# Start-up loading of the constant table and gains, the table's column order, and the semaphore list

A Trainium2 kernel in raw Bass, reviewed for correctness before it was run.

## The reference

~~~python
import math
import jax, jax.numpy as jnp
from jax import lax
import numpy as np
D_MODEL = 1024
BATCH = 1
SEQ = 512
DEPTH = 2
DEC_BATCH = 1
DEC_SEQ = 512
PAST_LEN = 128
MLA_HEADS = 8
MLA_NOPE = 64
MLA_ROPE = 32
MLA_V = 64
Q_LORA = 256
KV_LORA = 128
ROPE_THETA = 10000.0
Q_BLOCK = 128
GDN_HEADS = 8
GDN_DK = 64
GDN_DV = 64
CONV_WIDTH = 3
CHUNK = 64
D_FF = -(-8 * D_MODEL // (3 * 256)) * 256
NORM_EPS = 1e-6
MIX_WIDTH = MLA_HEADS * MLA_V + GDN_HEADS * GDN_DV
QKV_CH = GDN_HEADS * (2 * GDN_DK + GDN_DV)
IN_SPLITS = (Q_LORA, KV_LORA, MLA_ROPE, QKV_CH, GDN_HEADS * GDN_DV, 2 * GDN_HEADS, 2 * GDN_HEADS)
IN_COLS = sum(IN_SPLITS)
IN_SPLIT_POINTS = tuple(int(v) for v in np.cumsum(IN_SPLITS)[:-1])
kernel_name = "hymba_mla_gdn_bidir_encoder"
def rms_norm(x, g):
    xf = x.astype(jnp.float32)
    y = xf * lax.rsqrt(jnp.mean(xf * xf, axis=-1, keepdims=True) + NORM_EPS)
    return (y * g.astype(jnp.float32)).astype(x.dtype)
def l2_normalize(x):
    xf = x.astype(jnp.float32)
    return xf * lax.rsqrt(jnp.sum(xf * xf, axis=-1, keepdims=True) + NORM_EPS)
def rope_tables(seq):
    pos = jnp.arange(seq, dtype=jnp.float32)
    inv = ROPE_THETA ** (-jnp.arange(0, MLA_ROPE, 2, dtype=jnp.float32) / MLA_ROPE)
    ang = pos[:, None] * inv[None, :]
    return jnp.cos(ang), jnp.sin(ang)
def apply_rope(x, cos, sin):
    c = cos[None, :, None, :].astype(x.dtype)
    s = sin[None, :, None, :].astype(x.dtype)
    x1, x2 = x[..., : MLA_ROPE // 2], x[..., MLA_ROPE // 2:]
    return jnp.concatenate([x1 * c - x2 * s, x2 * c + x1 * s], axis=-1)
def mla_mixer(q_lat, kv_lat, k_rope, q_norm, w_q_up, kv_norm, w_kv_up, cos, sin):
    B, S, _ = q_lat.shape
    q = (rms_norm(q_lat, q_norm) @ w_q_up).reshape(B, S, MLA_HEADS, MLA_NOPE + MLA_ROPE)
    q = jnp.concatenate([q[..., :MLA_NOPE], apply_rope(q[..., MLA_NOPE:], cos, sin)], axis=-1)
    kv = (rms_norm(kv_lat, kv_norm) @ w_kv_up).reshape(B, S, MLA_HEADS, MLA_NOPE + MLA_V)
    k_nope, v = kv[..., :MLA_NOPE], kv[..., MLA_NOPE:]
    k_pe = apply_rope(k_rope[:, :, None, :], cos, sin)
    k = jnp.concatenate([k_nope, jnp.broadcast_to(k_pe, (B, S, MLA_HEADS, MLA_ROPE))], axis=-1)
    scale = (MLA_NOPE + MLA_ROPE) ** -0.5
    nb = S // Q_BLOCK
    qb = jnp.moveaxis(q.reshape(B, nb, Q_BLOCK, MLA_HEADS, MLA_NOPE + MLA_ROPE), 1, 0)
    def attend(q_blk):
        s = jnp.einsum('bqhd,bkhd->bhqk', q_blk, k).astype(jnp.float32) * scale
        p = jax.nn.softmax(s, axis=-1).astype(v.dtype)
        return jnp.einsum('bhqk,bkhv->bqhv', p, v)
    o = lax.map(attend, qb)
    return jnp.moveaxis(o, 0, 1).reshape(B, S, MLA_HEADS * MLA_V)
def depthwise_conv_centred(x, w):
    C = x.shape[-1]
    return lax.conv_general_dilated(
        x, w[:, None, :].astype(x.dtype), window_strides=(1,),
        padding=[(CONV_WIDTH // 2, CONV_WIDTH // 2)],
        dimension_numbers=('NWC', 'WIO', 'NWC'), feature_group_count=C)
def gated_delta_chunked(q, k, v, g, beta):
    B, S, H, DK = q.shape
    DV = v.shape[-1]
    n = S // CHUNK
    def to_chunks(t):
        t = jnp.moveaxis(t.astype(jnp.float32), 2, 1)
        return t.reshape((B, H, n, CHUNK) + t.shape[3:])
    q = to_chunks(q) * (DK ** -0.5)
    k = to_chunks(k)
    v = to_chunks(v)
    g = to_chunks(g)
    beta = to_chunks(beta)
    gc = jnp.cumsum(g, axis=-1)
    idx = jnp.arange(CHUNK)
    incl = idx[:, None] >= idx[None, :]
    strict = idx[:, None] > idx[None, :]
    decay = jnp.exp(jnp.where(incl, gc[..., :, None] - gc[..., None, :], -jnp.inf))
    kb = k * beta[..., None]
    m = jnp.where(strict, jnp.einsum('bhnid,bhnjd->bhnij', kb, k) * decay, 0.0)
    rhs = jnp.concatenate([v * beta[..., None], kb * jnp.exp(gc)[..., None]], axis=-1)
    sol = lax.linalg.triangular_solve(m, rhs, left_side=True, lower=True, unit_diagonal=True)
    u, w = sol[..., :DV], sol[..., DV:]
    attn = jnp.einsum('bhnid,bhnjd->bhnij', q, k) * decay
    qg = q * jnp.exp(gc)[..., None]
    kg = k * jnp.exp(gc[..., -1:] - gc)[..., None]
    g_last = jnp.exp(gc[..., -1])
    xs = tuple(jnp.moveaxis(t, 2, 0) for t in (qg, kg, u, w, attn, g_last))
    def step(state, inp):
        qg_c, kg_c, u_c, w_c, attn_c, gl_c = inp
        v_new = u_c - jnp.einsum('bhcd,bhdv->bhcv', w_c, state)
        o = jnp.einsum('bhcd,bhdv->bhcv', qg_c, state) + jnp.einsum('bhij,bhjv->bhiv', attn_c, v_new)
        state = state * gl_c[..., None, None] + jnp.einsum('bhcd,bhcv->bhdv', kg_c, v_new)
        return state, o
    _, o = lax.scan(step, jnp.zeros((B, H, DK, DV), jnp.float32), xs)
    o = jnp.moveaxis(o, 0, 2).reshape(B, H, S, DV)
    return jnp.moveaxis(o, 1, 2)
def gdn_mixer(qkv, z, a, b, conv_w, a_log, dt_bias, gdn_norm):
    B, S, _ = qkv.shape
    qkv = jax.nn.silu(depthwise_conv_centred(qkv, conv_w))
    qd = GDN_HEADS * GDN_DK
    q = l2_normalize(qkv[..., :qd].reshape(B, S, GDN_HEADS, GDN_DK))
    k = l2_normalize(qkv[..., qd:2 * qd].reshape(B, S, GDN_HEADS, GDN_DK))
    v = qkv[..., 2 * qd:].reshape(B, S, GDN_HEADS, GDN_DV)
    a = a.astype(jnp.float32).reshape(B, S, 2, GDN_HEADS)
    b = b.astype(jnp.float32).reshape(B, S, 2, GDN_HEADS)
    g = -jnp.exp(a_log.astype(jnp.float32)) * jax.nn.softplus(a + dt_bias.astype(jnp.float32))
    beta = jax.nn.sigmoid(b)
    o_fwd = gated_delta_chunked(q, k, v, g[:, :, 0], beta[:, :, 0])
    flip = lambda t: jnp.flip(t, axis=1)
    o_bwd = flip(gated_delta_chunked(flip(q), flip(k), flip(v), flip(g[:, :, 1]), flip(beta[:, :, 1])))
    o = (o_fwd + o_bwd).astype(qkv.dtype)
    o = rms_norm(o, gdn_norm) * jax.nn.silu(z.reshape(B, S, GDN_HEADS, GDN_DV))
    return o.reshape(B, S, GDN_HEADS * GDN_DV)
def trunk(x, norm_attn, w_in, q_norm, w_q_up, kv_norm, w_kv_up, conv_w, a_log, dt_bias,
          gdn_norm, w_out, norm_ffn, w_gate, w_up, w_down, norm_final):
    cos, sin = rope_tables(x.shape[1])
    for l in range(DEPTH):
        h = rms_norm(x, norm_attn[l]) @ w_in[l]
        q_lat, kv_lat, k_rope, qkv, z, a, b = jnp.split(h, IN_SPLIT_POINTS, axis=-1)
        y_mla = mla_mixer(q_lat, kv_lat, k_rope, q_norm[l], w_q_up[l], kv_norm[l], w_kv_up[l], cos, sin)
        y_gdn = gdn_mixer(qkv, z, a, b, conv_w[l], a_log[l], dt_bias[l], gdn_norm[l])
        x = x + jnp.concatenate([y_mla, y_gdn], axis=-1) @ w_out[l]
        hn = rms_norm(x, norm_ffn[l])
        x = x + (jax.nn.silu(hn @ w_gate[l]) * (hn @ w_up[l])) @ w_down[l]
    return rms_norm(x, norm_final)
def setup_inputs(seed: int = 0) -> dict:
    key = jax.random.key(seed)
    ks = jax.random.split(key, 20)
    f32 = jnp.float32
    def w(k, shape, fan_in):
        return jax.random.normal(k, shape, f32) * (fan_in ** -0.5)
    def gain(k, shape):
        return 1.0 + 0.02 * jax.random.normal(k, shape, f32)
    dt = jnp.exp(jax.random.uniform(ks[12], (DEPTH, 2, GDN_HEADS), f32, math.log(1e-3), math.log(1e-1)))
    return {
        "x_prompt": jax.random.normal(ks[0], (BATCH, SEQ, D_MODEL), f32),
        "x_sample": jax.random.normal(ks[1], (DEC_BATCH, DEC_SEQ, D_MODEL), f32),
        "norm_attn": gain(ks[2], (DEPTH, D_MODEL)),
        "w_in": w(ks[3], (DEPTH, D_MODEL, IN_COLS), D_MODEL),
        "q_norm": gain(ks[4], (DEPTH, Q_LORA)),
        "w_q_up": w(ks[5], (DEPTH, Q_LORA, MLA_HEADS * (MLA_NOPE + MLA_ROPE)), Q_LORA),
        "kv_norm": gain(ks[6], (DEPTH, KV_LORA)),
        "w_kv_up": w(ks[7], (DEPTH, KV_LORA, MLA_HEADS * (MLA_NOPE + MLA_V)), KV_LORA),
        "conv_w": w(ks[8], (DEPTH, CONV_WIDTH, QKV_CH), CONV_WIDTH),
        "a_log": jnp.log(jax.random.uniform(ks[9], (DEPTH, 2, GDN_HEADS), f32, 1.0, 16.0)),
        "dt_bias": dt + jnp.log(-jnp.expm1(-dt)),
        "gdn_norm": gain(ks[10], (DEPTH, GDN_DV)),
        "w_out": w(ks[11], (DEPTH, MIX_WIDTH, D_MODEL), MIX_WIDTH),
        "norm_ffn": gain(ks[13], (DEPTH, D_MODEL)),
        "w_gate": w(ks[14], (DEPTH, D_MODEL, D_FF), D_MODEL),
        "w_up": w(ks[15], (DEPTH, D_MODEL, D_FF), D_MODEL),
        "w_down": w(ks[16], (DEPTH, D_FF, D_MODEL), D_FF),
        "norm_final": gain(ks[17], (D_MODEL,)),
    }
def reference(x_prompt, x_sample, norm_attn, w_in, q_norm, w_q_up, kv_norm, w_kv_up, conv_w,
              a_log, dt_bias, gdn_norm, w_out, norm_ffn, w_gate, w_up, w_down, norm_final):
    y_prompt = trunk(x_prompt, norm_attn, w_in, q_norm, w_q_up, kv_norm, w_kv_up, conv_w, a_log,
                     dt_bias, gdn_norm, w_out, norm_ffn, w_gate, w_up, w_down, norm_final)
    y_sample = trunk(x_sample, norm_attn, w_in, q_norm, w_q_up, kv_norm, w_kv_up, conv_w, a_log,
                     dt_bias, gdn_norm, w_out, norm_ffn, w_gate, w_up, w_down, norm_final)
    return (y_prompt, y_sample)
_drawn_inputs = setup_inputs
def setup_inputs(seed=0):
    import zlib
    import numpy as np
    out = dict(_drawn_inputs(seed))
    spreads = {}
    factors = {'q_norm': 8.0, 'kv_norm': 8.0, 'gdn_norm': 3.859, 'norm_ffn': 2.701, 'norm_final': 2.867}
    for name, (base, spread) in spreads.items():
        noise = np.random.default_rng([zlib.crc32(name.encode()), seed]).standard_normal(out[name].shape)
        drawn = base * np.exp(spread * noise) if base else spread * noise
        out[name] = __import__('jax').numpy.asarray(drawn.astype(out[name].dtype))
    for name, factor in factors.items():
        out[name] = (out[name] * factor).astype(out[name].dtype)
    return out
~~~

## The kernel before

This version passed the check below.

Parts that the change does not touch are left out, as marked.

~~~python
from contextlib import ExitStack
import numpy as np
import concourse.bass as bass
from concourse import mybir
F32 = mybir.dt.float32
F32R = mybir.dt.float32r
ALU = mybir.AluOpType
ACT = mybir.ActivationFunctionType
AX_X = mybir.AxisListType.X
P = 128
D = 1024
KD = D // P
S = 512
NSEQ = 2
DEPTH = 2
HEADS = 8
NOPE, ROPE, DV = 64, 32, 64
QK = NOPE + ROPE
Q_LORA, KV_LORA = 256, 128
FF = 2816
NF = FF // P
EPS = 1e-6
ATT_SCALE = float(QK) ** -0.5
CH = 64
NCH = S // CH
PAIRS = HEADS // 2
SW = PAIRS * CH
BD = PAIRS * P
LEVELS = 6
DOWN_K = (8, 7, 7)
W_IN, W_Q, W_KV, W_OUT, W_GU, W_DOWN = 20, 2, 2, KD, 2 * NF, 3 * KD
B_Q = W_IN
B_KV = B_Q + W_Q
B_OUT = B_KV + W_KV
B_GU = B_OUT + W_OUT
B_DOWN = B_GU + W_GU
BLOCKS = B_DOWN + W_DOWN
BW = KD * P
T_Q = W_IN
T_KN = T_Q + HEADS
T_V = T_KN + HEADS
T_OUT = T_V + S // P
T_GU = T_OUT + KD
T_DOWN = T_GU + 2 * NF
TILES = T_DOWN + KD
L_LAT, L_Y, L_FFN, L_A = KD, KD + 3, KD + 7, 2 * KD + 7
SPLITS = L_A + NF
TMPS = L_A
N_FFN, SUMS = 1, 2
Q_FFN, SQUARES = KD, 2 * KD
PT_QLAT, PT_KVLAT, PT_MISC, PT_Q, PT_K, PT_V, PT_Z = 0, 2, 3, 4, 8, 12, 16
LAT_SQ_AT, LAT_SUM_AT = 6, 10
ROW_B = 32
C_NF, C_QN, C_KVN, C_CONV, C_DT, C_ALOG, C_GN = 0, 8, 10, 11, 47, 48, 49
NPAR = 50
def constants():
    t = np.arange(CH)
    cols, at = [], {}
    def add(name, m):
        full = np.zeros((P, m.shape[1]), np.float32)
        full[:m.shape[0]] = m
        at[name] = (sum(c.shape[1] for c in cols), m.shape[1])
        cols.append(full)
    def two(m):
        return np.kron(np.eye(2), m)
    le, ge = t[:, None] <= t[None, :], t[:, None] >= t[None, :]
    gt, lt = t[:, None] > t[None, :], t[:, None] < t[None, :]
    add("ones", np.ones((P, P)))
    add("eps", np.full((P, 1), EPS))
    add("ones_pair", two(np.ones((CH, CH))))
    add("eye", np.eye(P))
    add("after0", two(gt))
    add("after1", two(lt))
    add("upto0", np.tile(le, (2, 1)))
    add("upto1", np.tile(ge, (2, 1)))
    add("eye_pair", np.tile(np.eye(CH), (2, 1)))
    for d in range(2):
        for l in range(LEVELS):
            s = 1 << l
            j, i = t[:, None], t[None, :]
            if d:
# ... lines 82 to 87 left out
            for q in range(PAIRS):
                m[d * HEADS + 2 * q + p, d * PAIRS + q] = 1
                m[ROW_B + d * HEADS + 2 * q + p, 8 + d * PAIRS + q] = 1
        add(f"pick{p}", m)
    pos = np.arange(S, dtype=np.float32)
    inv = np.float32(10000.0) ** (-np.arange(0, ROPE, 2, dtype=np.float32) / np.float32(ROPE))
    ang = pos[:, None] * inv[None, :].astype(np.float32)
    cos, sin = np.cos(ang).T, np.sin(ang).T
    rope = np.zeros((P, S))
    rope[64:96] = np.concatenate([cos, cos])
    rope[96:128] = np.concatenate([-sin, sin])
    add("rope", rope)
    return np.concatenate(cols, 1).astype(np.float32), at
def build(nc, xT, w_in, w_q, w_kv, w_out, w_gu, w_down, par, gains, const, out):
    _, at = constants()
    with ExitStack() as ctx:
        base = 17536
        total = (229344 - base) // 4
        pos = 0
        def take(name, shape, dt=F32):
            nonlocal pos
            n = int(np.prod(shape[1:]))
            assert pos + n <= total, (name, pos + n, total)
            t = nc.alloc_sbuf_tensor_at(name, shape, dt, offset=base + 4 * pos)
            pos += (n + 7) // 8 * 8
            return t
        X = take("X", [P, NSEQ, KD, S])
# ... lines 115 to 120 left out
        C = take("C", [P, const.shape[1]])
        PAR = take("PAR", [P, NPAR])
        GAIN = take("GAIN", [P, DEPTH + 1, KD])
        NEGA = take("NEGA", [P, 1])
# ... lines 125 to 129 left out
        PRJ = take("PRJ", [P, W_IN, S])
        O = PRJ[:, 0:4, :]
# ... lines 132 to 135 left out
        LAT = take("LAT", [P, 5, S])
        pos = here
        KH = take("KH", [QK, HEADS, S])
        QH = take("QH", [QK, HEADS, S])
        V = take("V", [P, S // P, HEADS * DV])
        VS = take("VS", [P, 2, S // P, DV])
        here, pos = pos, h_at + PAIRS * S
        RT = take("RT", [P, 2, S])
        pos = here
        pos = work
        PEXP = take("PEXP", [P, 2, S])
        PT = take("PT", [P, S // P, S])
        pos = work
        GT = take("GT", [P, NCH, 16])
        G = take("G", [P, S])
# ... lines 151 to 179 left out
        SG = take("SG", [P, 2, S])
# ... lines 181 to 189 left out
        def spread(ap, n, w=CH):
            return ap.unsqueeze(2).to_broadcast([P, n, w])
        def each(ap, n=PAIRS, w=CH):
            return ap.unsqueeze(1).to_broadcast([P, n, w])
        def tile_of(t, i, rows=slice(0, P)):
            return t[rows, bass.ds(i, 1), :].rearrange("p o t -> p (o t)")
        def x_tile(s, k):
            return X[:, bass.ds(s, 1), k, :].rearrange("p o t -> p (o t)")
        bank = [ctx.enter_context(nc.psum_tensor(f"bank{i}", [P, S], F32)) for i in range(8)]
        ss_bank = bank[7]
        def sem(name):
            return ctx.enter_context(nc.semaphore(name))
        norm_const_loaded, const_loaded, par_loaded = sem("norm_const_loaded"), sem("const_loaded"), sem("par_loaded")
        x_loaded = [sem("x_loaded0"), sem("x_loaded1")]
        out_written = [sem("out_written0"), sem("out_written1")]
        w_loaded = [sem("w_loaded0"), sem("w_loaded1")]
        w_hi, w_lo, down_part = sem("w_hi_ready"), sem("w_lo_ready"), sem("down_part_used")
        sq_ready, sq_used, ln_ready, rstd_ready = (
            sem("sq_ready"), sem("sq_used"), sem("ln_ready"), sem("rstd_ready"))
        tmp_ready, hi_ready, lo_ready = sem("tmp_ready"), sem("hi_ready"), sem("lo_ready")
        tile_ready = sem("tile_ready")
        tile_free = [sem("tile_free0"), sem("tile_free1")]
        conv_step, silu_ready = sem("conv_step"), sem("silu_ready")
        krope_parts, krope_ready = sem("krope_parts"), sem("krope_ready")
        qrope_parts, qrope_ready, qnope_ready = sem("qrope_parts"), sem("qrope_ready"), sem("qnope_ready")
# ... lines 215 to 218 left out
        pt_psum, pt_ready, yhi_ready, ylo_ready = (
            sem("pt_psum_ready"), sem("pt_ready"), sem("yhi_ready"),
            sem("ylo_ready"))
        pv_done = [sem("pv_done_even"), sem("pv_done_odd")]
        g_zero, gate_step, decay_step = sem("g_zero"), sem("gate_step"), sem("decay_step")
        gt_psum, gt_ready, l2_ready, o_zero = sem("gt_psum_ready"), sem("gt_ready"), sem("l2_ready"), sem("o_zero")
        lat_sq, lat_sum, lat_ln, lat_rstd = sem("lat_sq_ready"), sem("lat_sum_ready"), sem("lat_ln"), sem("lat_rstd_ready")
        head_sq, head_sum, head_ln, head_rstd = (
            sem("head_sq_ready"), sem("head_sum_ready"), sem("head_ln"), sem("head_rstd_ready"))
        gated_step, fin_ready = sem("gated_step"), sem("fin_ready")
        idle = {str(x.engine): sem(f"idle_{i}") for i, x in enumerate((nc.tensor, nc.vector, nc.scalar, nc.gpsimd))}
        per_dir = ("staged kv_staged decay_rhs decay_psum beta_psum decay_exp cols_exp dtm db kbe_qg kk_psum "
                   "mt_at nat_psum kg_ready bv_ready masked b1_psum y_psum y_ready z_psum zt_psum t_ready tt_ready ks_psum r_ready vn_psum "
                   "vn_ready su_psum o_psum scaled state_new o_added").split()
        gs = [{n: sem(f"{n}{d}") for n in per_dir} for d in range(2)]
        B = [bank[0:3] + bank[6:7], bank[3:6] + bank[7:8]]
        def wait_x(e, it, half):
            for b in range(2):
                e.wait_ge(tile_free[b], it * (TILES // 2) + (half * (T_GU // 2) + 1))
        def wait_tile_out(e, it, t):
            e.wait_ge(tile_free[t % 2], it * (TILES // 2) + (t // 2 + 2))
        def alone(e):
            e.sem_inc(idle[str(e.engine)], 1)
        block = ctx.enter_context(nc.Block())
        @block.sync
        def _(e):
            for s_, n in ((lo_ready, 2), (w_lo, 2), (sq_used, 2), (tile_free[0], 1), (tile_free[1], 1),
                          (ln_ready, 1), (ylo_ready, 1), (pv_done[0], 1), (pv_done[1], 1), (down_part, 1), (gs[0]["o_added"], 1), (gs[1]["o_added"], 1)):
                e.sem_inc(s_, n)
            e.dma_start(C[:, 0:P + 1], const[:, 0:P + 1]).then_inc(norm_const_loaded, 16)
            e.dma_start(GAIN[:, :, :], gains).then_inc(norm_const_loaded, 16)
            e.dma_start(X[:, 0, :, :], xT[0].rearrange("k p t -> p k t")).then_inc(x_loaded[0], 16)
            e.dma_start(C[:, P + 1:], const[:, P + 1:]).then_inc(const_loaded, 16)
            with e.Fori(0, DEPTH) as L, e.Fori(0, NSEQ) as s:
                it = L * NSEQ + s
                def load(b, slot, src, width):
                    e.wait_ge(w_lo, it * BLOCKS + (b + 1))
                    e.dma_start(Wraw[:, slot, 0:width], src).then_inc(w_loaded[slot], 16)
                def load_pair(i, b0, n, w, width):
                    for j in range(2):
                        load(i + (b0 + j), j, w[bass.ds(L * n + i + j, 1), :, :].rearrange("o p n -> p (o n)"), width)
                def loads(b0, n, w, width, first=0):
                    with e.Fori(first, n // 2) as half:
                        load_pair(half * 2, b0, n, w, width)
                load_pair(0, 0, W_IN, w_in, BW)
                wait_x(e, it, 0)
                e.dma_start(PAR[:, :], par[bass.ds(L, 1), :, :].rearrange("o p n -> p (o n)")).then_inc(par_loaded, 16)
                loads(0, W_IN, w_in, BW, 1)
                loads(B_Q, W_Q, w_q, BW)
# ... lines 268 to 275 left out
                            src = w_down[bass.ds(L * KD + j + jj, 1), :, at_k * P:(at_k + nk) * P]
                            load(j * 3 + (B_DOWN + 3 * jj + r), (3 * jj + r) % 2,
                                 src.rearrange("o p n -> p (o n)"), nk * P)
                            at_k += nk
            for s in range(NSEQ):
                for k in range(KD):
                    e.wait_ge(fin_ready, s * KD + k + 1)
                    e.dma_start(out[s, k], tmp[:, k % 2, :]).then_inc(out_written[k % 2], 16)
            for slot in range(2):
                e.wait_ge(out_written[slot], 16 * NSEQ * KD // 2)
        @block.scalar
        def _(e):
            e.wait_ge(norm_const_loaded, 32)
            e.wait_ge(x_loaded[0], 16)
            def square(inp, q0, k):
                e.wait_ge(sq_used, q0 + (k + 1 + (k == 0)))
                alone(e)
                e.activation(sq[:, k % 2, :], inp, ACT.Square).then_inc(sq_ready, 1)
            def root(n0, n, q0, k, width):
                e.wait_ge(sq_used, q0 + (k + 2))
                e.activation(rstd[:, :], ss_bank[:, :], ACT.Ln, scale=1.0 / width, bias=c("eps"))\
                    .then_inc(ln_ready, 1)
                e.wait_ge(ln_ready, n0 + (n + 2))
                e.activation(rstd[:, :], rstd[:, :], ACT.Exp, scale=-0.5).then_inc(rstd_ready, 1)
            def split_attn(m, k):
                e.wait_ge(tmp_ready, m + (k + 1))
                e.activation(H_hi[:, k, :], tmp[:, k % 2, :], ACT.Copy).then_inc(hi_ready, 1)
            for k in range(KD):
                square(X[:, 0, k, :], 0, k)
            root(0, 0, 0, KD, D)
            e.dma_start(X[:, 1, :, :], xT[1].rearrange("k p t -> p k t")).then_inc(x_loaded[1], 16)
            for k in range(KD):
                split_attn(0, k)
            e.wait_ge(const_loaded, 16)
            with e.Fori(0, DEPTH) as L, e.Fori(0, NSEQ) as s:
                it = e.snap(L * NSEQ + s)
                n0, q0, l0, m0 = it * SUMS, it * SQUARES, it * SPLITS, it * TMPS
                b0, t0 = it * BLOCKS, it * TILES
                def split_w(b, slot, width, used):
                    e.wait_ge(w_loaded[slot], b0 * 8 + ((b - slot) * 8 + 16))
                    if used is not None:
                        e.wait_ge(used[0], used[1])
                    e.activation(Whi[:, slot, 0:width], Wraw[:, slot, 0:width], ACT.Copy).then_inc(w_hi, 1)
                def after_tile(t):
                    return tile_ready, t0 + (t + 1)
                def split_tmp(l, dst):
# ... lines 322 to 362 left out
                def outputs_high(hp):
                    e.wait_ge(pv_done[1], it * PAIRS + hp + 2)
                    alone(e)
                    e.activation(tile_of(H_hi, hp), bank[6][:, :], ACT.Copy).then_inc(yhi_ready, 1)
                def attend(hp, first):
                    for odd in range(2):
                        h4 = (it * HEADS + hp * 2 + odd) * 4
# ... lines 370 to 389 left out
                for b in range(2):
                    split_w(B_OUT + b, b, BW, None)
                e.wait_ge(par_loaded, it * 16 + 16)
                e.wait_ge(g_zero, it + 1)
                e.activation(G2[0:16, 0, :], PRJ[0:16, PT_MISC, :], ACT.Abs, bias=PAR[0:16, C_DT:C_DT + 1])\
# ... lines 395 to 479 left out
                for d in range(2):
                    g, q = gdn[d], gs[d]
                    e.wait_ge(q["o_added"], it * NCH + 1)
                    e.wait_ge(q["state_new"], it * (NCH + 1) + 1)
                    alone(e)
                    stage_cols(d, 0)
# ... lines 486 to 496 left out
                with e.Fori(0, W_OUT // 2) as half:
# ... lines 498 to 500 left out
                    for j in range(2):
                        e.wait_ge(tile_free[j], it * (TILES // 2) + (half + (T_OUT // 2 + 2)))
                        e.wait_ge(sq_used, q0 + i + (Q_FFN + j + 1))
                        alone(e)
                        xt = X[:, bass.ds(s, 1), bass.ds(i + j, 1), :].rearrange("p o k t -> p (o k t)")
                        e.activation(sq[:, j, :], xt, ACT.Square).then_inc(sq_ready, 1)
                root(n0, N_FFN, q0, Q_FFN + KD, D)
                for k in range(KD):
                    split_tmp(L_FFN + k, H_hi[:, k, :])
                def gate_up(f, last):
                    for j in range(2):
                        fj = f + j
# ... lines 513 to 547 left out
                            for k in range(2) if j == 1 else range(2, KD):
                                square(x_tile(1 - s, k), q0 + SQUARES, k)
                            if j == 2:
                                root(n0 + SUMS, 0, q0 + SQUARES, KD, D)
            wait_x(e, DEPTH * NSEQ, 0)
            q0 = DEPTH * NSEQ * SQUARES + KD
            for k in range(KD):
                square(X[:, 1, k, :], q0, k)
            e.wait_ge(fin_ready, KD)
            root(DEPTH * NSEQ * SUMS, 1, q0, KD, D)
        @block.gpsimd
        def _(e):
            e.wait_ge(norm_const_loaded, 32)
            def low_attn(l, k):
                e.wait_ge(hi_ready, l + (k + 1))
                e.tensor_tensor(H_lo[:, k, :], tmp[:, k % 2, :], H_hi[:, k, :].bitcast(F32), ALU.subtract)\
                    .then_inc(lo_ready, 1)
            for k in range(KD):
                low_attn(0, k)
            e.wait_ge(const_loaded, 16)
            with e.Fori(0, DEPTH) as L, e.Fori(0, NSEQ) as s:
                it = e.snap(L * NSEQ + s)
                l0, b0, t0 = it * SPLITS, it * BLOCKS, it * TILES
                def low_w(b, slot, width):
                    e.wait_ge(w_hi, b0 + (b + 1))
                    e.tensor_tensor(Wlo[:, slot, 0:width], Wraw[:, slot, 0:width],
                                    Whi[:, slot, 0:width].bitcast(F32), ALU.subtract).then_inc(w_lo, 1)
                def low_tmp(l, parity, dst, hi):
                    e.wait_ge(hi_ready, l0 + (l + 1))
                    e.tensor_tensor(dst, tmp[:, parity, :], hi.bitcast(F32), ALU.subtract).then_inc(lo_ready, 1)
                for b in range(2):
                    low_w(b, b, BW)
# ... lines 580 to 592 left out
                alone(e)
                def stage_pair(hp, first):
                    for odd in range(2):
                        e.wait_ge(pv_done[odd], it * PAIRS + hp + 1)
# ... lines 597 to 616 left out
                for d in range(2):
                    for n in ("kc", "vc", "st"):
                        ms = e.memset(gdn[d][n][:, :], 0.0)
                    ms.then_inc(gs[d]["state_new"], 1)
                def decay_rhs(st):
                    for d in range(2):
# ... lines 623 to 626 left out
                        e.tensor_tensor(pairs(g["rr"][:, SW:]), spread(g["col"][:, 4:8], PAIRS),
                                        each(c("eye_pair")), ALU.mult).then_inc(q["decay_rhs"], 1)
                def step(n, last):
                    st = e.snap(it * NCH + n)
                    for l in range(LEVELS):
                        for d in range(2):
                            g, q = gdn[d], gs[d]
                            if l == 0:
                                e.wait_ge(q["mt_at"], st * 2 + 1)
                            elif l == 2:
                                e.wait_ge(q["tt_ready"], st * 6 + 1)
                            elif l > 2:
                                e.wait_ge(q["y_psum"], st * 5 + (l - 2))
                            join = c(f"join{d}{l}").rearrange("p (h t) -> p h t", h=2).unsqueeze(1)
                            e.tensor_tensor(halves(g["ml"][:, l % 2, :]), twice(g["mt"]),
                                            join.to_broadcast([P, PAIRS, 2, CH]), ALU.mult).then_inc(q["masked"], 1)
                    for d in range(2):
                        g, q = gdn[d], gs[d]
                        e.wait_ge(q["cols_exp"], st + 1)
                        e.wait_ge(q["state_new"], st + it + 1)
                        e.wait_ge(q["kbe_qg"], st * 2 + 2)
                        e.wait_ge(q["masked"], st * 6 + 6)
                        e.tensor_tensor(pairs(g["ssc"][:, :]), pairs(g["st"][:, :]),
                                        spread(g["col"][:, 8:12], PAIRS, P), ALU.mult).then_inc(q["scaled"], 1)
                    if not last:
                        decay_rhs(st + 1)
# ... lines 653 to 662 left out
                for k in range(KD):
                    low_tmp(L_FFN + k, (L_FFN + k) % 2, H_lo[:, k, :], H_hi[:, k, :])
                def gate_up(f, last):
                    for j in range(2):
                        for m in range(2):
# ... lines 668 to 673 left out
                with e.Fori(0, NF // 2 - 1) as half:
                    f = half * 2
                    gate_up(f, False)
                gate_up(NF - 2, True)
                for j in range(KD):
                    for r in range(3):
                        if j or r == 2:
                            low_w(3 * j + (B_DOWN + r), (3 * j + r) % 2, DOWN_K[r] * P)
                        if r < 2 and 3 <= j < 7:
                            low_attn(l0 + SPLITS, 2 * (j - 3) + r)
        @block.vector
        def _(e):
            e.wait_ge(norm_const_loaded, 32)
            e.wait_ge(x_loaded[0], 16)
            def normalise_attn(inp, gain, n, l, k):
                e.wait_ge(rstd_ready, n + 1)
                e.wait_ge(lo_ready, l + (k + 1 + (k == 0)))
                alone(e)
                e.scalar_tensor_tensor(tmp[:, k % 2, :], inp, gain, rstd[:, :], ALU.mult, ALU.mult)\
                    .then_inc(tmp_ready, 1)
            for k in range(KD):
                normalise_attn(X[:, 0, k, :], GAIN[:, 0, k:k + 1], 0, 0, k)
            e.wait_ge(const_loaded, 16)
            with e.Fori(0, DEPTH) as L, e.Fori(0, NSEQ) as s:
                it = e.snap(L * NSEQ + s)
                n0, l0, t0 = it * SUMS, it * SPLITS, it * TILES
                def tmp_free(l):
                    e.wait_ge(lo_ready, l0 + (l + 1 + (isinstance(l, int) and l == 0)))
                def normalise(inp, gain, n, l, scale=None):
                    if scale is None:
                        scale = rstd[:, :]
                        e.wait_ge(rstd_ready, n0 + (n + 1))
                    tmp_free(l)
                    e.scalar_tensor_tensor(tmp[:, l % 2, :], inp, gain, scale, ALU.mult, ALU.mult)\
                        .then_inc(tmp_ready, 1)
                e.wait_ge(par_loaded, it * 16 + 16)
                for t in range(PT_Z):
                    e.wait_ge(tile_ready, t0 + (t + 1))
# ... lines 712 to 734 left out
                e.wait_ge(krope_parts, it * 3 + 2)
                e.tensor_tensor(r0, r0, r1, ALU.add).then_inc(krope_parts, 1)
                r0, r1 = sq[64:96, 0, :], sq[64:96, 1, :]
                for h in range(HEADS):
# ... lines 739 to 746 left out
                    wait_tile_out(e, it, t)
                    e.tensor_tensor(QH[64:96, h, :], r0, r1, ALU.add).then_inc(qrope_ready, 1)
                for h in range(HEADS):
                    t = T_KN + h
# ... lines 751 to 760 left out
                def bias(h4, j):
                    e.wait_ge(max_ready, h4 + (j + 1))
                    j = j % 4
                    e.tensor_scalar(stat[:, j, 1:2], stat[:, j, 0:1], -ATT_SCALE, None, ALU.mult)\
                        .then_inc(bias_ready, 1)
                def attend(hp, first, last):
                    for odd in range(2):
                        h4 = (it * HEADS + hp * 2 + odd) * 4
# ... lines 769 to 819 left out
                def step(n, last):
# ... lines 821 to 854 left out
                    for l in range(1, LEVELS):
                        for d in range(2):
# ... lines 857 to 862 left out
                            e.wait_ge(q["zt_psum"], st * 5 + l)
                            e.wait_ge(q["tt_ready"], st * 6 + l)
                            e.tensor_tensor(g["TT"][:, :], g["TT"][:, :], B[d][2][:, :], ALU.subtract)\
                                .then_inc(q["tt_ready"], 1)
                    for d in range(2):
                        g, q = gdn[d], gs[d]
                        e.wait_ge(q["ks_psum"], st + 1)
                        e.wait_ge(q["bv_ready"], st + 1)
                        e.tensor_tensor(g["r"][:, :], g["bv"][:, :], B[d][0][:, :], ALU.subtract)\
                            .then_inc(q["r_ready"], 1)
                    if not last:
                        decays(st + 1)
                    for d in range(2):
                        g, q = gdn[d], gs[d]
                        e.wait_ge(q["o_psum"], st + 1)
                        e.wait_ge(q["scaled"], st + 1)
                        e.tensor_tensor(g["st"][:, :], g["ssc"][:, :], B[d][2][:, :], ALU.add)\
                            .then_inc(q["state_new"], 1)
                        e.wait_ge(gs[1 - d]["o_added"], st + (1 + d))
                        alone(e)
                        oc = O[:, :, bass.ds(chunk[d] * CH, CH)]
                        e.tensor_tensor(oc, oc, pairs(B[d][0][:, 0:SW]), ALU.add).then_inc(q["o_added"], 1)
                decays(it * NCH)
                e.wait_ge(o_zero, it + 1)
# ... lines 887 to 890 left out
                for d in range(2):
                    e.wait_ge(gs[d]["o_added"], it * NCH + NCH + 1)
                alone(e)
                for t in range(4):
# ... lines 895 to 906 left out
                def residual(t, b, k):
                    e.wait_ge(tile_ready, t0 + t + 1)
                    xt = X[:, bass.ds(s, 1), bass.ds(k, 1), :].rearrange("p o k t -> p (o k t)")
                    e.tensor_tensor(xt, xt, bank[b][:, :], ALU.add).then_inc(tile_free[b], 1)
                with e.Fori(0, KD // 2) as half:
                    i = half * 2
# ... lines 913 to 933 left out
            for s in range(NSEQ):
                for k in range(KD):
                    n = s * KD + k
                    e.wait_ge(rstd_ready, DEPTH * NSEQ * SUMS + s + 1)
                    if n == 0:
                        e.wait_ge(lo_ready, DEPTH * NSEQ * SPLITS + KD + 2)
                    if n >= 2:
                        e.wait_ge(out_written[k % 2], 16 * (n // 2))
                    e.scalar_tensor_tensor(tmp[:, k % 2, :], X[:, s, k, :], GAIN[:, DEPTH, k:k + 1], rstd[:, :],
                                           ALU.mult, ALU.mult).then_inc(fin_ready, 1)
        @block.tensor
        def _(e):
            e.wait_ge(norm_const_loaded, 32)
            def sum_squares(ones, n_idx, q_idx, k, slot, first, last):
                e.wait_ge(sq_ready, q_idx + (k + 1))
                if first:
                    e.wait_ge(ln_ready, n_idx + 1)
                e.matmul(ss_bank[:, :], ones, sq[:, slot, :], start=first, stop=last).then_inc(sq_used, 1)
            for k in range(KD):
                sum_squares(c("ones"), 0, 0, k, k % 2, k == 0, k == KD - 1)
            e.wait_ge(const_loaded, 16)
            with e.Fori(0, DEPTH) as L, e.Fori(0, NSEQ) as s:
                it = e.snap(L * NSEQ + s)
                n0, q0, l0 = it * SUMS, it * SQUARES, it * SPLITS
                b0, t0 = it * BLOCKS, it * TILES
                def bank_free(t, b):
                    e.wait_ge(tile_free[b], it * (TILES // 2) + ((t - b) // 2 + 1))
                def weights(b):
                    e.wait_ge(w_lo, b0 + (b + 3))
                def three(out_, w, a, first, last):
                    e.matmul(out_, w[0], a[0], start=first, stop=False)
                    e.matmul(out_, w[0], a[1], start=False, stop=False)
                    return e.matmul(out_, w[1], a[0], start=False, stop=last)
                def w_part(slot, a, n):
                    return Whi[:, slot, a:a + n], Wlo[:, slot, a:a + n]
                def dense(slot, b, k0=KD, split=None):
                    for k in range(KD):
                        if k >= k0:
                            e.wait_ge(lo_ready, l0 + (split + k + 3))
                        mm = three(bank[b][:, :], w_part(slot, k * P, P), (H_hi[:, k, :], H_lo[:, k, :]),
                                   k == 0, k == KD - 1)
                    return mm
                def dense_pair(i, b, t, k0=KD, split=None):
                    for j in range(2):
                        weights(i * 2 + (b + j))
                        e.wait_ge(tile_free[j], it * (TILES // 2) + (i + (t // 2 + 1)))
                        dense(j, j, KD if j else k0, split).then_inc(tile_ready, 1)
                dense_pair(0, 0, 0, 0, 0)
                with e.Fori(1, LAT_SUM_AT // 2) as i:
# ... lines 983 to 1023 left out
                alone(e)
                def scores(hp, odd, j, first=False):
                    h = it * HEADS + hp * 2 + odd
                    if j == 0:
# ... lines 1028 to 1030 left out
                    e.matmul(bank[2 + j % 2][:, :], RT[0:QK, odd, j * P:(j + 1) * P],
                             tile_of(KH, hp * 2 + odd, slice(0, QK)), start=True, stop=True).then_inc(sc_ready, 1)
                def attend(hp, last):
                    for odd in range(2):
                        h4 = (it * HEADS + hp * 2 + odd) * 4
# ... lines 1036 to 1105 left out
                def step(n, last):
# ... lines 1107 to 1114 left out
                    for d in range(2):
                        g, q = gdn[d], gs[d]
                        e.wait_ge(q["o_added"], st + 1)
                        e.wait_ge(q["cols_exp"], st + 1)
                        e.wait_ge(q["db"], st * 2 + 2)
                        e.wait_ge(q["kv_staged"], st * 2 + 2)
                        alone(e)
                        turned(B[d][0], g["kc"])
                        turned(B[d][1], g["vc"]).then_inc(q["nat_psum"], 1)
                    for d in range(2):
                        g, q = gdn[d], gs[d]
                        e.wait_ge(q["masked"], st * 6 + 1)
                        alone(e)
                        turned(B[d][2], g["ml"][:, 0, :]).then_inc(q["b1_psum"], 1)
                    for l in range(1, LEVELS):
                        for d in range(2):
                            g, q = gdn[d], gs[d]
                            e.wait_ge(q["t_ready"], st * 5 + l)
                            e.wait_ge(q["masked"], st * 6 + (l + 1))
                            if l == 1:
                                e.wait_ge(q["kg_ready"], st + 1)
                            alone(e)
                            heads(B[d][0][:, :], g["ml"][:, l % 2, :], g["T"]).then_inc(q["y_psum"], 1)
                        for d in range(2):
                            g, q = gdn[d], gs[d]
                            e.wait_ge(q["y_ready"], st * 5 + l)
                            e.wait_ge(q["tt_ready"], st * 6 + l)
                            if l == 1:
                                e.wait_ge(q["bv_ready"], st + 1)
                            alone(e)
                            if l < LEVELS - 1:
                                heads(B[d][1][:, :], g["TT"], g["ys"]).then_inc(q["z_psum"], 1)
                            heads(B[d][2][:, :], g["ys"], g["TT"]).then_inc(q["zt_psum"], 1)
                    for d in range(2):
                        g, q = gdn[d], gs[d]
                        e.wait_ge(q["state_new"], st + it + 1)
                        e.wait_ge(q["kbe_qg"], st * 2 + 2)
                        alone(e)
                        heads(B[d][0][:, :], g["kbe"], g["st"]).then_inc(q["ks_psum"], 1)
                    for d in range(2):
                        g, q = gdn[d], gs[d]
                        e.wait_ge(q["r_ready"], st + 1)
                        e.wait_ge(q["tt_ready"], st * 6 + 6)
                        alone(e)
                        heads(B[d][1][:, :], g["TT"], g["r"]).then_inc(q["vn_psum"], 1)
                    if not last:
                        for d in range(2):
                            e.wait_ge(gs[d]["mt_at"], st * 2 + 2)
                        decays(st + 1)
                    for d in range(2):
                        g, q = gdn[d], gs[d]
                        e.wait_ge(q["vn_ready"], st + 1)
                        alone(e)
                        if not last:
                            betas(d)
                        heads(B[d][2][:, :], g["kg"], g["vn"])
                        for p in range(PAIRS):
# ... lines 1172 to 1174 left out
                            mm = e.matmul(B[d][0][:, t], g["vn"][:, w], g["at"][:, t], start=False, stop=True)
                        mm.then_inc(q["o_psum"], 1)
                decays(it * NCH)
                for d in range(2):
                    betas(d)
                with e.Fori(0, NCH - 1) as n:
                    step(n, False)
                step(NCH - 1, True)
                head_sums(8, 4, 2)
                e.wait_ge(ylo_ready, it * PAIRS + PAIRS + 1)
                dense_pair(0, B_OUT, T_OUT, 4, L_Y - 4)
                dense_pair(1, B_OUT, T_OUT)
                def ffn_sums(i, first=False, last=False):
                    for j in range(2):
                        sum_squares(c("ones"), n0 + N_FFN, q0, i * 2 + (Q_FFN + j), j, first and j == 0, last and j == 1)
                ffn_sums(0, first=True)
                with e.Fori(2, W_OUT // 2) as i:
                    dense_pair(i, B_OUT, T_OUT)
                    ffn_sums(i - 1)
                ffn_sums(W_OUT // 2 - 1, last=True)
                dense_pair(0, B_GU, T_GU, 0, L_FFN)
                with e.Fori(1, NF) as f:
                    dense_pair(f, B_GU, T_GU)
                def down_pair(i):
                    for j in range(2):
                        e.wait_ge(tile_free[j], it * (TILES // 2) + (i + (T_DOWN // 2 + 1)))
                        k0 = 0
# ... lines 1202 to 1221 left out
def kernel(**inputs):
# ... lines 1223 to 1256 left out
    args = [nc.dram_tensor(k, v.shape, mybir.dt.from_np(v.dtype), kind="ExternalInput").ap() for k, v in arrays.items()]
    args.append(nc.dram_tensor("out", (NSEQ, KD, P, S), F32, kind="ExternalOutput").ap())
# ... lines 1259 to 1263 left out
~~~

## The change

The constant table was loaded in two pieces, so that the first norm could start on `ones` and `eps` while the rest was still in flight. This version loads the whole table in one DMA and counts it with the gains on a single semaphore, `const_loaded`, which each compute engine waits for once at its start. The `eps` column no longer has to sit next to `ones`, so it moves to the end of the table. A per-direction semaphore name with no role left, `su_psum`, is dropped, and two long lines are wrapped.

~~~diff
--- before.py
+++ after.py
@@ -65,9 +65,8 @@
         return np.kron(np.eye(2), m)
     le, ge = t[:, None] <= t[None, :], t[:, None] >= t[None, :]
     gt, lt = t[:, None] > t[None, :], t[:, None] < t[None, :]
     add("ones", np.ones((P, P)))
-    add("eps", np.full((P, 1), EPS))
     add("ones_pair", two(np.ones((CH, CH))))
     add("eye", np.eye(P))
     add("after0", two(gt))
     add("after1", two(lt))
@@ -96,8 +95,9 @@
     rope = np.zeros((P, S))
     rope[64:96] = np.concatenate([cos, cos])
     rope[96:128] = np.concatenate([-sin, sin])
     add("rope", rope)
+    add("eps", np.full((P, 1), EPS))
     return np.concatenate(cols, 1).astype(np.float32), at
 def build(nc, xT, w_in, w_q, w_kv, w_out, w_gu, w_down, par, gains, const, out):
     _, at = constants()
     with ExitStack() as ctx:
@@ -198,9 +198,9 @@
         bank = [ctx.enter_context(nc.psum_tensor(f"bank{i}", [P, S], F32)) for i in range(8)]
         ss_bank = bank[7]
         def sem(name):
             return ctx.enter_context(nc.semaphore(name))
-        norm_const_loaded, const_loaded, par_loaded = sem("norm_const_loaded"), sem("const_loaded"), sem("par_loaded")
+        const_loaded, par_loaded = sem("const_loaded"), sem("par_loaded")
         x_loaded = [sem("x_loaded0"), sem("x_loaded1")]
         out_written = [sem("out_written0"), sem("out_written1")]
         w_loaded = [sem("w_loaded0"), sem("w_loaded1")]
         w_hi, w_lo, down_part = sem("w_hi_ready"), sem("w_lo_ready"), sem("down_part_used")
@@ -227,10 +227,10 @@
             sem("head_sq_ready"), sem("head_sum_ready"), sem("head_ln"), sem("head_rstd_ready"))
         gated_step, fin_ready = sem("gated_step"), sem("fin_ready")
         idle = {str(x.engine): sem(f"idle_{i}") for i, x in enumerate((nc.tensor, nc.vector, nc.scalar, nc.gpsimd))}
         per_dir = ("staged kv_staged decay_rhs decay_psum beta_psum decay_exp cols_exp dtm db kbe_qg kk_psum "
-                   "mt_at nat_psum kg_ready bv_ready masked b1_psum y_psum y_ready z_psum zt_psum t_ready tt_ready ks_psum r_ready vn_psum "
-                   "vn_ready su_psum o_psum scaled state_new o_added").split()
+                   "mt_at nat_psum kg_ready bv_ready masked b1_psum y_psum y_ready z_psum zt_psum t_ready "
+                   "tt_ready ks_psum r_ready vn_psum vn_ready o_psum scaled state_new o_added").split()
         gs = [{n: sem(f"{n}{d}") for n in per_dir} for d in range(2)]
         B = [bank[0:3] + bank[6:7], bank[3:6] + bank[7:8]]
         def wait_x(e, it, half):
             for b in range(2):
@@ -244,12 +244,11 @@
         def _(e):
             for s_, n in ((lo_ready, 2), (w_lo, 2), (sq_used, 2), (tile_free[0], 1), (tile_free[1], 1),
                           (ln_ready, 1), (ylo_ready, 1), (pv_done[0], 1), (pv_done[1], 1), (down_part, 1), (gs[0]["o_added"], 1), (gs[1]["o_added"], 1)):
                 e.sem_inc(s_, n)
-            e.dma_start(C[:, 0:P + 1], const[:, 0:P + 1]).then_inc(norm_const_loaded, 16)
-            e.dma_start(GAIN[:, :, :], gains).then_inc(norm_const_loaded, 16)
+            e.dma_start(C[:, :], const).then_inc(const_loaded, 16)
+            e.dma_start(GAIN[:, :, :], gains).then_inc(const_loaded, 16)
             e.dma_start(X[:, 0, :, :], xT[0].rearrange("k p t -> p k t")).then_inc(x_loaded[0], 16)
-            e.dma_start(C[:, P + 1:], const[:, P + 1:]).then_inc(const_loaded, 16)
             with e.Fori(0, DEPTH) as L, e.Fori(0, NSEQ) as s:
                 it = L * NSEQ + s
                 def load(b, slot, src, width):
                     e.wait_ge(w_lo, it * BLOCKS + (b + 1))
@@ -284,9 +283,9 @@
             for slot in range(2):
                 e.wait_ge(out_written[slot], 16 * NSEQ * KD // 2)
         @block.scalar
         def _(e):
-            e.wait_ge(norm_const_loaded, 32)
+            e.wait_ge(const_loaded, 32)
             e.wait_ge(x_loaded[0], 16)
             def square(inp, q0, k):
                 e.wait_ge(sq_used, q0 + (k + 1 + (k == 0)))
                 alone(e)
@@ -305,9 +304,8 @@
             root(0, 0, 0, KD, D)
             e.dma_start(X[:, 1, :, :], xT[1].rearrange("k p t -> p k t")).then_inc(x_loaded[1], 16)
             for k in range(KD):
                 split_attn(0, k)
-            e.wait_ge(const_loaded, 16)
             with e.Fori(0, DEPTH) as L, e.Fori(0, NSEQ) as s:
                 it = e.snap(L * NSEQ + s)
                 n0, q0, l0, m0 = it * SUMS, it * SQUARES, it * SPLITS, it * TMPS
                 b0, t0 = it * BLOCKS, it * TILES
@@ -556,16 +554,15 @@
             e.wait_ge(fin_ready, KD)
             root(DEPTH * NSEQ * SUMS, 1, q0, KD, D)
         @block.gpsimd
         def _(e):
-            e.wait_ge(norm_const_loaded, 32)
+            e.wait_ge(const_loaded, 32)
             def low_attn(l, k):
                 e.wait_ge(hi_ready, l + (k + 1))
                 e.tensor_tensor(H_lo[:, k, :], tmp[:, k % 2, :], H_hi[:, k, :].bitcast(F32), ALU.subtract)\
                     .then_inc(lo_ready, 1)
             for k in range(KD):
                 low_attn(0, k)
-            e.wait_ge(const_loaded, 16)
             with e.Fori(0, DEPTH) as L, e.Fori(0, NSEQ) as s:
                 it = e.snap(L * NSEQ + s)
                 l0, b0, t0 = it * SPLITS, it * BLOCKS, it * TILES
                 def low_w(b, slot, width):
@@ -682,9 +679,9 @@
                         if r < 2 and 3 <= j < 7:
                             low_attn(l0 + SPLITS, 2 * (j - 3) + r)
         @block.vector
         def _(e):
-            e.wait_ge(norm_const_loaded, 32)
+            e.wait_ge(const_loaded, 32)
             e.wait_ge(x_loaded[0], 16)
             def normalise_attn(inp, gain, n, l, k):
                 e.wait_ge(rstd_ready, n + 1)
                 e.wait_ge(lo_ready, l + (k + 1 + (k == 0)))
@@ -692,9 +689,8 @@
                 e.scalar_tensor_tensor(tmp[:, k % 2, :], inp, gain, rstd[:, :], ALU.mult, ALU.mult)\
                     .then_inc(tmp_ready, 1)
             for k in range(KD):
                 normalise_attn(X[:, 0, k, :], GAIN[:, 0, k:k + 1], 0, 0, k)
-            e.wait_ge(const_loaded, 16)
             with e.Fori(0, DEPTH) as L, e.Fori(0, NSEQ) as s:
                 it = e.snap(L * NSEQ + s)
                 n0, l0, t0 = it * SUMS, it * SPLITS, it * TILES
                 def tmp_free(l):
@@ -942,17 +938,16 @@
                     e.scalar_tensor_tensor(tmp[:, k % 2, :], X[:, s, k, :], GAIN[:, DEPTH, k:k + 1], rstd[:, :],
                                            ALU.mult, ALU.mult).then_inc(fin_ready, 1)
         @block.tensor
         def _(e):
-            e.wait_ge(norm_const_loaded, 32)
+            e.wait_ge(const_loaded, 32)
             def sum_squares(ones, n_idx, q_idx, k, slot, first, last):
                 e.wait_ge(sq_ready, q_idx + (k + 1))
                 if first:
                     e.wait_ge(ln_ready, n_idx + 1)
                 e.matmul(ss_bank[:, :], ones, sq[:, slot, :], start=first, stop=last).then_inc(sq_used, 1)
             for k in range(KD):
                 sum_squares(c("ones"), 0, 0, k, k % 2, k == 0, k == KD - 1)
-            e.wait_ge(const_loaded, 16)
             with e.Fori(0, DEPTH) as L, e.Fori(0, NSEQ) as s:
                 it = e.snap(L * NSEQ + s)
                 n0, q0, l0 = it * SUMS, it * SQUARES, it * SPLITS
                 b0, t0 = it * BLOCKS, it * TILES
@@ -1185,9 +1180,10 @@
                 dense_pair(0, B_OUT, T_OUT, 4, L_Y - 4)
                 dense_pair(1, B_OUT, T_OUT)
                 def ffn_sums(i, first=False, last=False):
                     for j in range(2):
-                        sum_squares(c("ones"), n0 + N_FFN, q0, i * 2 + (Q_FFN + j), j, first and j == 0, last and j == 1)
+                        sum_squares(c("ones"), n0 + N_FFN, q0, i * 2 + (Q_FFN + j), j,
+                                    first and j == 0, last and j == 1)
                 ffn_sums(0, first=True)
                 with e.Fori(2, W_OUT // 2) as i:
                     dense_pair(i, B_OUT, T_OUT)
                     ffn_sums(i - 1)
~~~

## The check

The check is the build for the chip, then a run in the instruction-level simulator with its race detector on. The run must end, and the outputs must be finite and agree with the reference within bounds. The ways it can end:

A. it passes
B. a data race: two accesses to the same memory (SBUF, PSUM or DRAM) that nothing orders, a PSUM bank conflict among them
C. a semaphore race: a wait that different increments can meet, or an increment or clear that is not ordered with a wait and can change what the wait sees
D. deadlock or hang: instructions wait on each other for ever, whether the build finds the cycle, the simulator stops, or the run times out
E. NaN or inf turns up in an output or on the way
F. wrong values: finite, but they differ from the reference by more than the check allows
G. a read of memory that was never written or still holds another tile's data, or an access out of bounds
H. the build refuses the kernel: no space, an operand or instruction that the hardware rules do not allow, or a check of the builder such as low-precision accumulation
I. the chip stops the program with an error

## The review, before the run

**The shared load semaphore.** `const_loaded` now takes two increments of 16: `e.dma_start(C[:, :], const)` and `e.dma_start(GAIN[:, :, :], gains)`. Both may be in flight at once. The Trainium skill's DMA page warns that a partial count on a shared semaphore says nothing about which transfer landed.

The only safe threshold is therefore the full sum, 32. All four compute engines wait for exactly that as their first instruction: `e.wait_ge(const_loaded, 32)` in scalar, gpsimd, vector and tensor. The old `norm_const_loaded` had the same form with two DMAs and the same threshold, and it passed.

Neither DMA is inside a `Fori`, so the count stops at 32 and no later trip matters. A leftover `wait_ge(const_loaded, 16)` would be a fault, since either transfer's engines could meet it. The four old waits of 16, one per compute engine, are all removed in the diff. Sync never reads C.

**Reads of C, GAIN and X.**
- `c("ones")`, `c("eps")`, the joins and rope are read only by engines that have passed 32, so dropping the later wait loses no ordering.
- `normalise_attn` reads GAIN, and vector has waited for both transfers.
- X keeps its own `x_loaded` semaphores. The sync DMA of `X[:, 0]` still increments `x_loaded[0]`, and the scalar DMA of `X[:, 1]` is unchanged.

**Primed semaphores.** Sync still executes the `sem_inc` list before any DMA.
- `square` for k=0 waits for `sq_used` ≥ 2, which is the priming value.
- Tensor's first `sum_squares` waits for `sq_ready` ≥ 1 and `ln_ready` ≥ 1.
- The first `Ln` waits for `sq_used` ≥ 9 + 1 - 1 + 1 = 10, that is 2 primed plus 8 matmuls.
- The first increments by compute engines still follow the priming, because every compute engine waits for DMAs that sync issues after it.

Weight loads start on `w_lo` ≥ 1 and ≥ 2, met by the primed 2 as before.

**Column order.** `add` records each start in `at` from the widths already appended, so moving `eps` renumbers everything consistently. `ones` stays at 0, `ones_pair` moves from 129 to 128, and each later matrix moves down by one. The only visible literal offsets into the table were the two DMA slices with `P + 1`, and both are gone.

The table's width is the same, so `take("C", [P, const.shape[1]])` and every later SBUF address are unchanged. All columns are fp32, so any column start is aligned. `bias=c("eps")` is still a one-column operand.

**DMA shape.** The destination is all of C and the source is all of `const`, both `[128, N]` fp32. That is a plain HWDGE load with one contiguous row of roughly 11 KB per partition and no cast. It covers the union of the two former slices, so no column is left unwritten.

**Removed semaphore.** A surviving use of `su_psum` would be a KeyError at build. Its natural producer, `heads(B[d][2][:, :], g["kg"], g["vn"])`, carries no `then_inc`. Its natural consumer, the vector update of `st`, waits on `o_psum`, which the later matmul on the same engine raises. A wait on `su_psum` elsewhere would already have hung the earlier version, so the name appears unused.

The rewrapped string keeps a trailing space after `kk_psum` and after `t_ready`, so no two names fuse. Every other name is present. Three fewer semaphores are allocated, so their budget only loosens.

**Other lines.** The `ffn_sums` call is only wrapped; its arguments are identical. No PSUM bank, loop count or arithmetic changes. The cost is a later start for the first norm, which the check does not measure.

**Least trust.** The removal of `su_psum` deserves the least, because a use could hide in the lines left out. A hard-coded table offset there is the second worry.

Chances: A 96%, B 0.5%, C 0.7%, D 0.5%, E 0.2%, F 0.6%, G 0.3%, H 1%, I 0.2%.

Forecast: A.

## The result

The version passed the check.

## Which parts matter

Each of these was run through the same check:

- the change without its part at lines 202 to 232 (from `norm_const_loaded, const_loaded, par_loaded = sem("norm_const_loaded")`) of the kernel before: passed the check

## Why

The change touches start-up and bookkeeping only. Nothing changes in the arithmetic or in the loops.

**Threshold of the merged semaphore.** `const_loaded` receives 16 from `e.dma_start(C[:, :], const)` and 16 from the `GAIN` load, both outside any `Fori`. The total is 32, and scalar, gpsimd, vector and tensor each begin with `e.wait_ge(const_loaded, 32)`. The DMA page of the Trainium skill explains that each transfer's count climbs as its engines finish, so only the full sum shows that both have landed.

A first wait of 16 would have been the dangerous slip: partial counts of both transfers can meet it. A third increment of 16 on the semaphore, in flight together with these two, would also have made 32 ambiguous. Neither was run.

**First reads.** Tensor reads `c("ones")` and scalar reads `bias=c("eps")` in `root`, after that wait. Vector reads `GAIN` in `normalise_attn` after the same wait. X is still ordered by `x_loaded`. The later `e.wait_ge(const_loaded, 16)` lines are gone, and every engine that had one already waits for more at its start.

**`eps` and the single load belong together.** Before, `C[:, 0:P + 1]` held `ones` in columns 0 to 127 and `eps` in column 128. Now column 128 is the first of `ones_pair`, and `eps` is last. Had the split load stayed with the new order, the first `Ln` would have read an `eps` column that only the second DMA writes, with no wait on scalar between them. With one load of all columns the place of `eps` does not matter. The split load with the new column order was not run.

**Offsets.** `add` stores each start as the sum of the widths before it, so every name that stood after `eps` moves down by one consistently. The width of the table is the same, so `take("C", ...)` and the addresses after it do not move.

**Priming.** Sync still runs its `sem_inc` list before its DMAs, and each compute engine waits for those DMAs first. The first `root(0, 0, 0, KD, D)` waits for `sq_used` at `q0 + (k + 2)` = 10, which is 2 primed plus 8 matmuls.

**Declarations.** The change drops `norm_const_loaded` and the two `su_psum` semaphores, three in all. The whole change passes, so no surviving line needs those names while the kernel is built. The run without the part at lines 202 to 232 keeps those declarations, and it passes too. There `norm_const_loaded` is declared, but the changed loads do not raise it and the changed engines do not wait for it. So both forms of the declarations pass.

That run bears on the declarations alone. No run leaves out the merged load, the raised thresholds or the moved column, so for those the explanation rests on the code and on the passing run as a whole. Nothing shown measures the later start of the first norm.

## On a chip

The pass does not show the cost of waiting for the whole table before the first norm, and no chip run or timing is shown. That 32 means both loads have landed on a chip as well rests on the skill's DMA page, which says only the full count marks all data as landed.

## The review in hindsight

The forecast of A was right. The deciding step was "The only safe threshold is therefore the full sum, 32", checked on all four engines, together with the check that `at` recomputes every column start.

One sentence overstates the danger to the data: "A leftover `wait_ge(const_loaded, 16)` would be a fault". In the places where the old waits stood, each engine would already have passed 32, so such a wait would add nothing for data order. Whether the race detector would report it was not run. The fault would be 16 as an engine's first wait.

The derivation "9 + 1 - 1 + 1 = 10" reaches the right number by no formula in the code. `root` waits for `q0 + (k + 2)` with k = `KD` = 8.

The argument about `su_psum` showed that a wait without a producer would have hung. It did not exclude a producer and a consumer both in the lines left out, and the review named that place as the least trusted. The passing run closes it.

## What to carry to other kernels

When a table's columns are reordered, look for literal offsets and partial loads that assumed the old order. When a semaphore is retired, check its declaration, its increments and its waits together.
